# A change to a kernel

A Trainium2 kernel in Tile. Each change is traced through the code before it is run; then its result is given, and at the end why.

## The inputs

From the reference program:

~~~python
D_MODEL = 1024
BATCH = 1
SEQ = 256
DEPTH = 2
GRID_W = 64
HEAD_DIM = 64
A_Q_HEADS = 8
A_KV_HEADS = 2
ROPE_THETA = 10000.0
Q_BLOCK = 128
B_HEADS = 4
WIN_R = 8
WIN_C = 16
C_HEADS = 4
CONV_K = 5
GDN_CHUNK = 64
N_EXPERTS = 32
N_GROUPS = 8
TOP_K = 2
D_EXPERT = 512
DN_ALPHA = (2 * DEPTH) ** 0.25
DN_BETA = (8 * DEPTH) ** -0.25
A_Q_W = A_Q_HEADS * HEAD_DIM
A_KV_W = A_KV_HEADS * HEAD_DIM
B_W = B_HEADS * HEAD_DIM
C_W = C_HEADS * HEAD_DIM
IN_SPLITS = (A_Q_W, A_KV_W, A_KV_W,
             B_W, B_W, B_W,
             C_W, C_W, C_W, C_W,
             C_HEADS, C_HEADS, C_HEADS, C_HEADS,
             3 * D_MODEL)
IN_VALUE_BLOCKS = (2, 5, 8)
D_IN = sum(IN_SPLITS)
kernel_name = "hybrid_gqa_natten_gdn_moe_deepnorm"
F32 = jnp.float32
_drawn_inputs = setup_inputs
def setup_inputs(seed: int = 0) -> dict:
    key = jax.random.key(seed)
    ks = jax.random.split(key, 32)
    D = D_MODEL
    def nrm(k, shape, scale):
        return jax.random.normal(k, shape, F32) * scale
    col_scale = jnp.concatenate([
        jnp.full((n,), DN_BETA if i in IN_VALUE_BLOCKS else 1.0, F32)
        for i, n in enumerate(IN_SPLITS)]) * (D ** -0.5)
    dt = jnp.exp(jax.random.uniform(ks[8], (DEPTH, 2, C_HEADS), F32, math.log(1e-3), math.log(1e-1)))
    return {
        "x": nrm(ks[0], (BATCH, SEQ, D), 1.0),
        "ln0_g": 1.0 + nrm(ks[1], (D,), 0.01),
        "ln0_b": nrm(ks[2], (D,), 0.01),
        "w_in": jax.random.normal(ks[3], (DEPTH, D, D_IN), F32) * col_scale,
        "q_norm_g": 1.0 + nrm(ks[4], (DEPTH, HEAD_DIM), 0.01),
        "k_norm_g": 1.0 + nrm(ks[5], (DEPTH, HEAD_DIM), 0.01),
        "na_rpb": nrm(ks[6], (DEPTH, B_HEADS, 2 * WIN_R - 1, 2 * WIN_C - 1), 0.02),
        "conv_w": nrm(ks[7], (DEPTH, CONV_K, 3 * C_W), CONV_K ** -0.5),
        "A_log": jnp.log(jax.random.uniform(ks[9], (DEPTH, 2, C_HEADS), F32, 1.0, 16.0)),
        "dt_bias": dt + jnp.log(-jnp.expm1(-dt)),
        "gdn_norm_g": 1.0 + nrm(ks[10], (DEPTH, HEAD_DIM), 0.01),
        "w_branch_a": nrm(ks[11], (DEPTH, A_Q_W, D), A_Q_W ** -0.5),
        "w_branch_b": nrm(ks[12], (DEPTH, B_W, D), B_W ** -0.5),
        "w_branch_c": nrm(ks[13], (DEPTH, C_W, D), C_W ** -0.5),
        "w_out": nrm(ks[14], (DEPTH, D, D), DN_BETA * D ** -0.5),
        "ln1_g": 1.0 + nrm(ks[15], (DEPTH, D), 0.01),
        "ln1_b": nrm(ks[16], (DEPTH, D), 0.01),
        "w_router": nrm(ks[17], (D, N_EXPERTS), D ** -0.5),
        "router_bias": nrm(ks[18], (N_EXPERTS,), 0.01),
        "w1": nrm(ks[19], (DEPTH, N_EXPERTS, D, D_EXPERT), D ** -0.5),
        "w3": nrm(ks[20], (DEPTH, N_EXPERTS, D, D_EXPERT), DN_BETA * D ** -0.5),
        "w2": nrm(ks[21], (DEPTH, N_EXPERTS, D_EXPERT, D), DN_BETA * D_EXPERT ** -0.5),
        "ln2_g": 1.0 + nrm(ks[22], (DEPTH, D), 0.01),
        "ln2_b": nrm(ks[23], (DEPTH, D), 0.01),
    }
def setup_inputs(seed=0):
    import zlib
    import numpy as np
    out = dict(_drawn_inputs(seed))
    spreads = {}
    factors = {'ln0_g': 3.529,
     'ln0_b': 3.622,
     'q_norm_g': 8.0,
     'k_norm_g': 8.0,
     'na_rpb': 21.942,
     'gdn_norm_g': 8.0,
     'w_branch_a': 3.1,
     'ln1_g': 3.003,
     'ln1_b': 2.896,
     'ln2_g': 3.489,
     'ln2_b': 3.156}
    for name, (base, spread) in spreads.items():
        noise = np.random.default_rng([zlib.crc32(name.encode()), seed]).standard_normal(out[name].shape)
        drawn = base * np.exp(spread * noise) if base else spread * noise
        out[name] = __import__('jax').numpy.asarray(drawn.astype(out[name].dtype))
    for name, factor in factors.items():
        out[name] = (out[name] * factor).astype(out[name].dtype)
    return out
~~~

## The kernel

This version passes the check below. Parts that the changes do not touch are left out, as marked.

~~~python
import math
from contextlib import ExitStack, contextmanager
import numpy as np
import concourse.bass as bass
import concourse.tile as tile
from concourse import mybir
from concourse._compat import with_exitstack
F32 = mybir.dt.float32
F32R = mybir.dt.float32r
BF16 = mybir.dt.bfloat16
I32 = mybir.dt.int32
AF = mybir.ActivationFunctionType
OP = mybir.AluOpType
AX = mybir.AxisListType
PSUM = bass.MemoryType.PSUM
DRAM = bass.MemoryType.DRAM
D = 1024
S = 256
DEPTH = 2
NE = 32
NG = 8
F = 512
DIN = 5648
ALPHA = (2 * DEPTH) ** 0.25
NR = 15
NL = 7
NW = 4
NU = 4
AHEAD = 5
SPLIT = 3
EVERY = 12, 2
FREED = 1
PRI = 1000
SPRI = 400
XFREE = 'bqk'
RSPAWN, RLAG = "gc0", 7.52
POOL = (1, 2, 5, 13, 14, 15, 17, 18, 21, 23, 50, 62)
LAGS = {
# ... lines 39 to 44 left out
ORDER = ("ga0", "cqk", "cz", "cv", "akv", "aq", "ga1", "bqk", "bv", "gb0", "gb1", "gc0", "gc1")
CAP = 64
BIG = 1e30
TINY = 2.0 ** -126
CONST = {}
def _tie(n):
    i = np.arange(n)
    return np.where(i[None, :] < i[:, None], 0.0, TINY).reshape(1, n * n)
# ... lines 53 to 85 left out
    cols, at = [], 0
# ... lines 87 to 92 left out
_CONSTS = _consts()
KEPT = CONST["l2f"][0]
def bcast(ap, n=128):
    return bass.AP(tensor=ap.tensor, offset=ap.offset, ap=[[0, n]] + [list(x) for x in ap.ap])
@with_exitstack
def kernel_body(ctx: ExitStack, tc: tile.TileContext, a: dict, out: bass.AP):
    nc = tc.nc
    V, G, A, T, SP = nc.vector, nc.gpsimd, nc.scalar, nc.tensor, nc.sync
    cp = ctx.enter_context(tc.tile_pool(name="cp", bufs=1))
    ps = ctx.enter_context(tc.tile_pool(name="ps", bufs=1, space=PSUM))
    dr = ctx.enter_context(tc.tile_pool(name="dr", bufs=2, space=DRAM))
    scope, stacks = {}, {}
    def open_pool(side, name):
        if side in stacks:
            stacks.pop(side).close()
        stacks[side] = ExitStack()
        scope[side] = stacks[side].enter_context(
            tc.tile_pool(name=name + side[0], bufs=1, side=side, reuse_waits="tile"))
    @ctx.callback
    def close_pools():
        for side in ("right", "left"):
            stacks.pop(side).close()
    def pinned():
        return tc.manual_schedule(engines={mybir.EngineType.PE})
    def st(shape, tag, name, bufs=1, dt=F32, side="left"):
        return scope[side].tile(list(shape), dt, tag=tag, name=name, bufs=bufs)
    PLACES = {"X": {}, "B": {"big8": 1024, "cy1": 512, "cs0": 512}, "A": {"qTA": 1024, "gcs": 512, "cy0": 512},
# ... lines 120 to 128 left out
    BANKS = {"acc": 3, "one": 1, "s": 4}
    def bank(tag, name, shape=(128, 512)):
        return ps.tile(list(shape), F32, tag=tag, name=name, bufs=BANKS[tag])
    def tt(eng, o, x, y, op):
        return eng.tensor_tensor(out=o, in0=x, in1=y, op=op).ins
    def ts(eng, o, x, s1, op0, s2=None, op1=None):
        if op1 is None:
            eng.tensor_scalar(out=o, in0=x, scalar1=s1, scalar2=None, op0=op0)
        else:
            eng.tensor_scalar(out=o, in0=x, scalar1=s1, scalar2=s2, op0=op0, op1=op1)
    def stt(o, x, s, y, op0, op1):
        return V.scalar_tensor_tensor(out=o, in0=x, scalar=s, in1=y, op0=op0, op1=op1)
    clock = [0.0]
    def mm(o, l, r, start, stop):
        ins = T.matmul(o, l, r, start=start, stop=stop, skip_group_check=True).ins
        n = int(np.prod(r.shape[1:])) * (4 if r.dtype == F32 else 1)
        clock[0] += (0.66 if l.shape[-1] < 128 and n < 1024 else 1.0) * (n / 2400 + 0.015)
        return ins
    def tp(o, i):
        T.transpose(o, i, ident)
        clock[0] += 0.22
    def split(hi, lo, src, eng=V):
        return A.copy(hi, src).ins, eng.tensor_tensor(out=lo, in0=src, in1=hi.bitcast(F32), op=OP.subtract).ins
    def mm3(o, l, r, start, stop):
        (lh, ll), (rh, rl) = l, r
        mm(o, lh, rh, start, False)
        mm(o, lh, rl, False, False)
        mm(o, ll, rh, False, stop)
    cst = cp.tile([128, KEPT], F32, name="cst")
    def C(n):
        at, k = CONST[n]
        return cst[:, at:at + k] if at < KEPT else scope["cst"][:, at - KEPT:at - KEPT + k]
    def new_unit(x, name):
        return st((128, 1024), x, f"{x}_{name}", NW if x == "w" else NU, dt=F32 if x == "w" else F32R)
# ... lines 163 to 177 left out
    mhalf = cp.tile([128, 16], F32, name="mhalf")
    before, ones = (cp.tile([128, 128], BF16, name=n) for n in ("before", "ones"))
    rbias = cp.tile([128, NE], F32, name="rbias")
    h = cp.tile([128, 2, D], F32, name="h")
    hv = h.rearrange("p t (q k) -> p t k q", k=8)
    def rsqrt(o, x, scale, eps, n):
        with tc.high_priority(offset=PRI):
            ts(V, o, x, scale, OP.mult, eps, OP.add)
            return G.tensor_tensor(out=o, in0=o, in1=mhalf[:, :n], op=OP.pow)
    def bn(t, j, src=None):
        return V.bn_stats(out=scope["stats"][t][:, 6 * j:6 * j + 6],
                          in_=src[j] if src else h[:, t, j * 512:(j + 1) * 512]).ins
    def statistics(t, src=None, eps=1e-5, first=0):
        bs, mv = scope["stats"][t][:, :12], scope["stats"][t][:, 12:16]
        for j in range(first, 2):
            bn(t, j, src)
        V.bn_aggr(out=mv[:, 0:2], in_=bs)
        scope["rsqrt"] = rsqrt(mv[:, 2:3], mv[:, 1:2], 1.0, eps, 1)
        return mv
    def layernorm(t, gg, gb, src=None, eps=1e-5):
        normalise(t, gg, gb, statistics(t, src, eps), src)
    def centred(t, n, gg, mv, src=None):
        hs = h[:, t, n * 512:(n + 1) * 512]
        stt(hs, src[n] if src else hs, mv[:, 0:1], gg[:, n * 512:(n + 1) * 512], OP.subtract, OP.mult)
    def shifted(t, n, gb, mv):
        hs = h[:, t, n * 512:(n + 1) * 512]
        scope["normalised"] = stt(hs, hs, mv[:, 2:3], gb[:, n * 512:(n + 1) * 512], OP.mult, OP.add).ins
    def normalise(t, gg, gb, mv, src=None):
        for n in range(2):
            centred(t, n, gg, mv, src)
        for n in range(2):
            shifted(t, n, gb, mv)
    def stream(srcs, first, beside):
        loaded, ready = [], []
        def load():
            src, name = srcs[len(loaded)]
            k, n = src.shape[1:]
            w = (first.pop("w", None) or new_unit("w", name))[:, :k * n].rearrange("p (k f) -> p k f", k=k)
            SP.dma_start(w, src)
            loaded.append(w)
            beside(len(loaded))
        def cut():
            i = len(ready)
            w, name = loaded[i], srcs[i][1]
            k, n = w.shape[1:]
            u = [(first.pop(x, None) or new_unit(x, name))[:, :k * n].rearrange("p (k f) -> p k f", k=k)
                 for x in ("uh", "ul")]
            with tc.high_priority(offset=SPRI) if i >= SPLIT else ExitStack():
                made = split(u[0], u[1], w, G if i in POOL else V)
            ready.append(u)
            return made
        at = [0]
        def take():
            i = at[0]
            at[0] += 1
            for _ in range(2):
                while len(loaded) < min(len(srcs), i + AHEAD, len(ready) + NW):
                    load()
                while len(ready) < min(len(loaded), i + SPLIT):
                    cut()
            return ready[i]
# ... lines 239 to 241 left out
    def mixer(l, fetch, norm):
        gap, mix, gc, ym, units = scope["mixer"]
        sides, done = [], set()
        def spawn(name, gen, lag=0.0):
            sides.append([clock[0] + lag, name, gen, 0])
        def step(x):
            try:
                lag = next(x[2])
            except StopIteration:
                sides.remove(x)
                done.add(x[1])
                return
            if lag is None:
                lag = LAGS[x[1]][x[3]]
                x[3] += 1
            x[0] = clock[0] + lag
        def pump():
            for x in list(sides):
                if x[0] <= clock[0]:
                    step(x)
        def wait(name):
            while name not in done:
                x = min(sides, key=lambda x: x[0])
                clock[0] = max(clock[0], x[0])
                step(x)
        wi = a["w_in"][l]
        srcs = []
        def want(name, c0, w):
            for u in range(4):
                srcs.append((wi[256 * u:256 * u + 256, c0:c0 + w].rearrange("(k p) f -> p k f", p=128),
                             f"{name}{l}{u}"))
        COLS = {"cqk": (1536, 512), "cz": (2304, 272), "cv": (2048, 256), "akv": (512, 256), "aq": (0, 512),
# ... lines 274 to 279 left out
        NK = {"a": 4, "b": 2, "c": 2}
# ... lines 281 to 291 left out
        at = 0
# ... lines 293 to 306 left out
        def of(n, *shape):
            names = "abcd"[:len(shape)]
            w = where[n][:, :int(np.prod(shape))]
            if len(shape) == 1:
                return w
            return w.rearrange(f"p ({' '.join(names)}) -> p {' '.join(names)}", **dict(zip(names, shape)))
        def free(*gs):
            freed.update(gs)
            fetch_freed(FREED)
        def fetch_freed(n=NR):
            while n and places and places[0] in freed:
                places.pop(0)
                fetch()
                n -= 1
        take, cut = stream(srcs, units, lambda i: fetch_freed(int(len(srcs) - i >= EVERY[0] or i % EVERY[1] == 0)))
        def turn_in(t):
            ts_ = slice(t * 128, (t + 1) * 128)
            for j in range(2):
                b = bank("s", f"tp{l}{t}{j}")
                for k in range(4):
                    tp(b[:, k * 128:(k + 1) * 128], h[:, t, (4 * j + k) * 128:(4 * j + k + 1) * 128])
                bv = b.rearrange("p (k s) -> p k s", k=4)
                scope["turned"] = split(th[:, 4 * j:4 * j + 4, ts_], tl[:, 4 * j:4 * j + 4, ts_], bv)
# ... lines 330 to 344 left out
        def act(k, t=None):
            s = slice(0, S) if t is None else slice(t * 128, (t + 1) * 128)
            return th[:, k, s], tl[:, k, s]
        x8 = lambda ap: ap.rearrange("p (x d) -> p x d", d=64)
        first = scope["rsqrt"].ins
        cw, al, gn, wr = of("cw", 6, 5), of("al", 2, 8), of("gn", 3, 64), of("wr", 8, NE)
# ... lines 351 to 425 left out
        def chan(bs, uh, ul, u, k, m0, n):
            for m in range(n):
                c = slice((m0 + m) * 128, (m0 + m + 1) * 128)
                mm3(bs[m // 2][:, (m % 2) * S:(m % 2 + 1) * S], (uh[:, k, c], ul[:, k, c]),
                    act(2 * u + k), u == 0 and k == 0 and m % 2 == 0, u == 3 and k == 1)
# ... lines 431 to 475 left out
        def key_line(bs):
            for t in range(2):
                A.copy(vA[:, t], bs[t][:, 128:256])
                norm_rope(bs[t][:, :128], t, 2, 1, kA[:, t, :, 0], f"k{l}{t}")
                A.copy(kA[:, t, :, 1], kA[:, t, :, 0])
            yield
            b = bank("s", f"kTA{l}")
            for g_ in range(2):
                for t in range(2):
                    tp(b[:, g_ * 256 + t * 128:g_ * 256 + (t + 1) * 128], kA[:, t, g_].rearrange("p a d -> p (a d)"))
            A.copy(kT.rearrange("p g s -> p (g s)"), b)
# ... lines 487 to 499 left out
        def delta_line(vbank, zb):
# ... lines 501 to 516 left out
            def dh(ap8):
                return ap8.rearrange("p (d h) -> p d h", d=2)[:, :, None, :].to_broadcast([128, 2, 2, 4])
# ... lines 519 to 538 left out
            E = [E01[:, 0], E01[:, 1], E2m[:, 0]]
# ... lines 540 to 565 left out
            for i, (d, tri, lc) in enumerate(((0, "trif", "l2f"), (0, "strf", "l3f"), (1, "trib", "l2b"))):
                R = Rs[i]
# ... lines 568 to 630 left out
            Z = of("big7", 2, 8, 64)
# ... lines 632 to 655 left out
            d1 = dr.tile([16, 128, 16], F32, tag="d1", name=f"d1{l}")
# ... lines 657 to 671 left out
            d2 = dr.tile([2, 16, 128, 16], F32, tag="d2", name=f"d2{l}")
# ... lines 673 to 677 left out
            X = of("big5", 16, 64)
            Y = of("big6", 16, 64)
# ... lines 680 to 686 left out
            def mats(o, lt, rt):
                for x in range(8):
                    for c2 in range(2):
                        p0 = c2 * 64
                        mm(o[p0:p0 + 64, x * 64:x * 64 + 64], lt[p0:p0 + 64, x], rt[p0:p0 + 64, x], True, True)
# ... lines 692 to 734 left out
            def omm(l_, r_, t, c2, col, w):
                mm(ob[c2 * 64:c2 * 64 + 64, t * 256 + col:t * 256 + col + w], l_, r_, c2 not in started, True)
                started.add(c2)
# ... lines 738 to 815 left out
        def scores(heads, name):
            bs = [bank("s", f"s_{name}{hp}") for hp in range(2)]
            for t in range(2):
                for b, (q, k, _) in zip(bs, heads):
                    mm(b[:, t * 256:(t + 1) * 256], q[:, t * 128:(t + 1) * 128], k, True, True)
            return bs
# ... lines 822 to 836 left out
        def turn(pr, name):
            b = bank("s", f"pT_{name}")
            for kt in range(2):
                for t in range(2):
                    tp(b[:, kt * 256 + t * 128:kt * 256 + (t + 1) * 128], pr[:, t, kt * 128:(kt + 1) * 128])
            A.copy(pr.rearrange("p k s -> p (k s)"), b)
            return pr
        def values(br, m, pTs, vs):
            b = bank("s", f"o_{br}{l}{m}")
            for kt in range(2):
                for hp in range(2):
                    mm(b[hp * 64:hp * 64 + 64, :256], vs[hp][:, kt], pTs[hp][:, kt], kt == 0, kt == 1)
            split(yT[br][0][:, m], yT[br][1][:, m], b[:, :256])
# ... lines 850 to 867 left out
        def pair_a(m):
            g_ = m // 2
            return ([(qTA[p:p + 64, m], kT[p:p + 64, g_], None) for p in (0, 64)],
                    [vA[:, :, g_ * 64:g_ * 64 + 64]] * 2)
        bqk, vB = of("qA", 2, 2, S), of("kA", 2, 256)
        def pair_b(m):
            ub = of("ub", 2, 6, 64)
            with tc.issue_after(first):
                G.dma_start(ub, a["rpb"][l][:, 2 * m:2 * m + 2])
            def bias(i):
                return lambda t: ub[:, i, 2 - 2 * t:6 - 2 * t].rearrange("p a b -> p (a b)")
            return ([(bqk[p:p + 64, 0, m], bqk[p:p + 64, 1, m], bias(i)) for i, p in enumerate((0, 64))],
                    [vB[:, :, (2 * m + i) * 64:(2 * m + i) * 64 + 64] for i in range(2)])
        def attention_line():
            while not {"key", "query"} <= done:
                yield 1.0
            yield from attention("a", [lambda m=m: pair_a(m) for m in range(4)])
            while "b" not in done:
                yield 1.24
            yield from attention("b", [lambda m=m: pair_b(m) for m in range(2)])
            free("H")
        gth = {("a", n): mix[:, :, n * 512:(n + 1) * 512] for n in range(2)}
        def projections():
            for i, n in enumerate(ORDER):
# ... lines 892 to 895 left out
                if n == "cqk":
# ... lines 897 to 903 left out
                    conv(1, bs[1])
                elif n == "cz":
                    zb = [bank("acc", f"cz{l}{t}") for t in range(2)]
                    for u in range(4):
                        uh, ul = take()
                        for k in range(2):
                            for t in range(2):
                                mm3(zb[t][:, :272], act(2 * u + k, t), (uh[:, k], ul[:, k]),
                                    u == 0 and k == 0, u == 3 and k == 1)
                            yield
                elif n == "cv":
                    vbank = bank("acc", f"cv{l}")
                    for u in range(4):
# ... lines 917 to 920 left out
                    spawn("delta", delta_line(vbank, zb))
                elif n == "akv":
                    spawn("key", key_line((yield from token_major(n, 256))))
                elif n == "aq":
                    spawn("query", query_line((yield from token_major(n, 512))))
                elif n == "bqk":
                    bs = [bank("acc", f"bqk{l}{i}") for i in range(2)]
                    for u in range(4):
# ... lines 929 to 932 left out
                    for i in range(2):
                        A.copy(bqk[:, i].rearrange("p m s -> p (m s)"), bs[i])
                elif n == "bv":
                    bs = yield from token_major(n, 256)
                    for t in range(2):
# ... lines 938 to 949 left out
        def merge(br):
            nk = NK[br]
            w = 1024 // nk
            for u in range(nk):
                uh, ul = take()
                for t in range(2):
# ... lines 956 to 963 left out
                    if br != "a":
                        tt(G if br == "b" or t else V, mix[:, t, sl], mix[:, t, sl], x, OP.add)
                    if br == "c" and u == 1 and t == 0:
                        turn_mix(0)
                    yield
        def turn_mix(half):
            for k in (4 * half, 4 * half + 2):
                b = bank("s", f"tpm{l}{k}")
                for j in range(2):
                    for t in range(2):
                        tp(b[:, j * 256 + t * 128:j * 256 + (t + 1) * 128], mix[:, t, (k + j) * 128:(k + j + 1) * 128])
                bv = b.rearrange("p (k s) -> p k s", k=2)
                m = slice(k % 4, k % 4 + 2)
                A.mul(mh[half][:, m], bv, 0.5)
                stt(ml[half][:, m], bv, 0.5, mh[half][:, m].bitcast(F32), OP.mult, OP.subtract)
        def project():
            bs = [[bank("one" if t and n else "acc", f"wo{l}{t}{n}") for n in range(2)] for t in range(2)]
            def products(us, u, n, t):
                for k in range(2):
                    kk = 2 * u + k
                    tok = slice(t * 128, (t + 1) * 128)
                    mm3(bs[t][n], (mh[u // 2][:, kk % 4, tok], ml[u // 2][:, kk % 4, tok]), (us[0][:, k], us[1][:, k]), kk == 0, kk == 7)
            for u in range(2):
                for n in range(2):
                    us = take()
                    for t in range(2):
                        products(us, u, n, t)
                        yield
                    if u == 0 and n == 0:
                        turn_mix(1)
                        for i, name in enumerate(("ln1_g", "ln1_b")):
# ... lines 995 to 997 left out
            lgs = []
            fold = gap[:, :NE]
            V.tensor_reduce(out=fold, in_=ident.rearrange("p (j e) -> p e j", e=NE), axis=AX.X, op=OP.add)
            def residual(t, n):
                hs = h[:, t, n * 512:(n + 1) * 512]
                stt(hs, hs, ALPHA, bs[t][n], OP.mult, OP.add)
            def turn_out(t, j):
                b = bank("s", f"hx{l}{t}{j}")
                for k in range(4):
                    tp(b[:, k * 128:(k + 1) * 128], h[:, t, (4 * j + k) * 128:(4 * j + k + 1) * 128])
                A.copy(hx[:, t, 4 * j:4 * j + 4], b.rearrange("p (k s) -> p k s", k=4))
            def logits(t, j):
                if j == 0:
                    lgs.append(bank("s", f"lt{l}{t}"))
                for i in range(4):
                    mm(lgs[t][i * NE:(i + 1) * NE, :128], gwr[:, 4 * j + i], hx[:, t, 4 * j + i], j == 0, j == 1)
            def scaled(t, mv):
                part = gap[:, 64 + t * 128:192 + t * 128]
                copied = A.copy(part, lgs[t][:, :128]).ins
                lgs[t] = bank("s", f"lg{l}{t}")[:, :NE]
                scope["chosen"] = mm(lgs[t], part, fold, True, True)
                stt(lgs[t], lgs[t], mv[:, 2:3], bwr, OP.mult, OP.add)
                A.activation(lgs[t], lgs[t], AF.Exp, scale=-1.0)
                return copied
# ... lines 1022 to 1055 left out
            for i, op in ((0, OP.mult), (1, OP.add)):
                tt(G, hs, hs, mix[:, i, 512:], op)
            scope["logits"] = lgs
        spawn("attention", attention_line())
        for _ in projections():
# ... lines 1061 to 1065 left out
            if br == "c":
                wait("delta")
            for _ in merge(br):
                pump()
        for _ in project():
            pass
        fetch_freed()
    def fetcher(l):
        todo = []
        for e in range(NE + 1):
            if e < NE:
                for i in range(2):
                    for n in ("w1", "w3"):
                        todo.append((a[n][l][e].rearrange("(p k) f -> p k f", k=8)[:, 4 * i:4 * i + 4], f"{n}{l}{e}{i}"))
            if e:
                for i in range(2):
                    todo.append((a["w2"][l][e - 1][256 * i:256 * i + 256].rearrange("(p k) f -> p k f", k=2),
                                 f"w2{l}{e - 1}{i}"))
        got, at, lefts = [], [0], {}
        def left(j):
            return st((128, 2048), f"wl{j}", f"wl{l}{j}{len(got)}")
        def fetch(limit=NR):
            i = len(got)
            if i < min(limit, len(todo)):
                src, name = todo[i]
                right = i % (NR + NL) < NR
                j = i % (NR + NL) - NR
                w = st((128, 2048), "wr", name, NR, side="right") if right else lefts.pop(j, None) or left(j)
                w = w.rearrange("p (k f) -> p k f", k=src.shape[1])
                for k in [slice(0, None)] if i + 1 < len(todo) else [slice(0, 1), slice(1, 2)]:
                    SP.dma_start(w[:, k], src[:, k])
                got.append(w)
        def slab():
            at[0] += 1
            while len(got) < at[0]:
                fetch(at[0])
            return got[at[0] - 1]
        return fetch, slab, lambda js: lefts.update((j, left(j)) for j in js)
    def moe(l, fetch, slab, reserve):
        P, W, X, PT, ops, hid, hidT = {}, {}, {}, {}, {}, {}, {}
        new = {"P": lambda q: st((128, 2, 4, 64), "P", f"P{l}{q}", dt=F32R),
               "W": lambda p: st((128, 2, 2, 64), "W", f"W{l}{p}", 2),
               "PT": lambda p: st((128, 256), "PT", f"PT{l}{p}", dt=F32R),
               "hid": lambda e: st((128, 256), "hid", f"hid{l}{e}"),
               "hidT": lambda e: st((128, 2, 128), "hidT", f"hidT{l}{e}")}
        X[2] = st((128, 8, 2, 64), "xg", f"xg{l}2")
        W[0], W[1], P[0], PT[0] = (new[n](p) for n, p in (("W", 0), ("W", 1), ("P", 0), ("PT", 0)))
        rt = st((128, 288), "rt", f"rt{l}")
        scratch = st((128, 2048), "op", f"rs{l}")
        hid[0], hidT[0] = (new[n](0) for n in ("hid", "hidT"))
        fl = st((128, 1), "fl", f"fl{l}", dt=I32)
        reserve((1, 0, 2, 3))
        hs = [st((128, 2, 8, 128), n, f"{n}{l}", dt=F32R) for n in ("hh", "hl")]
        reserve((4, 5, 6))
        for _ in range(NL):
            fetch(NR + NL)
        def transpose_h(hx, t, name):
            for j in range(2):
                b = bank("s", f"{name}{t}{j}")
                for k in range(4):
                    for i in range(2):
                        mm(b[:, k * 128:(k + 1) * 128], hs[i][:, t, 4 * j + k].bitcast(F32), ident, i == 0, i == 1)
                A.copy(hx[:, 4 * j:4 * j + 4], b.rearrange("p (k s) -> p k s", k=4))
        pin = pinned()
        pin.__enter__()
        yb = [[bank("one" if t and n else "acc", f"my{l}{t}{n}") for n in range(2)] for t in range(2)]
        def start(t, n):
            mm(yb[t][n], ident, h[:, t, n * 512:(n + 1) * 512], True, False)
        with tc.issue_after(scope["chosen"]):
            start(0, 0)
            start(0, 1)
            start(1, 0)
            start(1, 1)
        for j in range(2):
            for t in range(2):
                k = slice(4 * j, 4 * j + 4)
                split(hs[0][:, t, k], hs[1][:, t, k], hv[:, t, k], G)
        comb, pos = (rt[:, 64 * i:64 * i + 64].rearrange("p (t e) -> p t e", t=2) for i in range(2))
        s, sel, loss = (scratch[:, 64 * i:64 * i + 64].rearrange("p (t e) -> p t e", t=2) for i in range(3))
        both = scratch[:, 192:224].bitcast(BF16).rearrange("p (t e) -> p t e", t=2)
        d4 = scratch[:, 256:512].rearrange("p (g i j) -> p g i j", i=4, j=4)
        d8 = scratch[:, 512:640].rearrange("p (t i j) -> p t i j", i=8, j=8)
        sm = rt[:, 128:].rearrange("p (a b) -> p a b", a=10)
        hi, lo = (sm[:, 2 * i:2 * i + 2].rearrange("p a b -> p (a b)").rearrange("p (x c) -> p x c", c=2)
                  for i in range(2))
        m1, ml, gs, ge = (sm[:, 4 + i] for i in range(4))
        r2 = sm[:, 8]
        slotw = r2[:, 12:14]
        for t in range(2):
            ts(V, s[:, t], scope["logits"][t], 1.0, OP.add)
        V.reciprocal(s, s)
        tt(V, sel, s, rbias[:, None, :].to_broadcast([128, 2, NE]), OP.add)
        gv = sel.rearrange("p t (g c) -> p (t g) c", c=4)
        pairs = lambda ap, n: (ap[:, :, None, :].to_broadcast([128, ap.shape[1], n, n]),
                               ap[:, :, :, None].to_broadcast([128, ap.shape[1], n, n]))
        tie = lambda d, n: C("tie").rearrange("p (i j) -> p i j", j=8)[:, None, :n, :n].to_broadcast([128, d.shape[1], n, n])
        tt(V, hi, gv[:, :, 0::2], gv[:, :, 1::2], OP.max)
        tt(V, lo, gv[:, :, 0::2], gv[:, :, 1::2], OP.add)
        tt(V, m1, hi[:, :, 0], hi[:, :, 1], OP.add)
        tt(V, ml, lo[:, :, 0], lo[:, :, 1], OP.max)
        tt(V, gs, m1, ml, OP.max)
        tt(V, d4, *pairs(gv, 4), OP.subtract)
        tt(V, d8, *pairs(gs.rearrange("p (t g) -> p t g", t=2), 8), OP.subtract)
        beaten = tt(V, d8, d8, tie(d8, 8), OP.is_ge)
        V.tensor_reduce(out=ge.rearrange("p (t g) -> p t g", t=2), in_=d8, axis=AX.X, op=OP.max)
        with tc.issue_after(beaten):
            tt(V, d4, d4, tie(d4, 4), OP.is_ge)
        V.tensor_reduce(out=loss.rearrange("p t (g c) -> p (t g) c", c=4), in_=d4, axis=AX.X, op=OP.add)
        stt(both.rearrange("p t (g c) -> p (t g) c", c=4), loss.rearrange("p t (g c) -> p (t g) c", c=4), 1.5,
            ge[:, :, None].to_broadcast([128, 16, 4]), OP.is_lt, OP.is_gt)
        b = bank("s", f"rk{l}")
        mm(b[:, 0:32], before, both[:, 0], True, True)
        mm(b[:, 32:64], ones, both[:, 0], True, False)
        mm(b[:, 32:64], before, both[:, 1], False, True)
        mm(b[:, 64:96], ones, both[:, 0], True, False)
        ranked = mm(b[:, 64:96], ones, both[:, 1], False, True)
        rkv = b[:, 0:64].rearrange("p (t e) -> p t e", t=2)
        stt(pos, rkv, 1.0, both, OP.add, OP.mult)
        pin.__exit__(None, None, None)
        def general():
            flag = nc.values_load(fl[0:1, 0:1], min_val=0, max_val=S)
            with tc.If(flag > CAP):
                hy = st((128, 8, 128), "xg", f"hy{l}")
                w = st((128, 2, 256), "P", f"ow{l}")
                u = st((128, 256), "hid", f"ou{l}")
                over = sm[:, 9, 0:1]
                with tc.For_i(0, NE) as e:
                    def part(n, i):
                        view = "o (k p) f -> p (o k) f" if n == "w2" else "o (p k) f -> p (o k) f"
                        src = a[n][l][bass.ds(e, 1)].rearrange(view, p=128)
                        per = src.shape[2] // 256
                        G.dma_start(w[:, i % 2], src[:, i // per, i % per * 256:i % per * 256 + 256])
                        return w[:, i % 2]
                    for t in range(2):
                        stt(over, pos[:, t, bass.ds(e, 1)], CAP + 0.5, comb[:, t, bass.ds(e, 1)], OP.is_gt, OP.mult)
                        transpose_h(hy, t, f"hy{l}")
                        b1, b3 = (bank("s", f"o{i}{l}{t}") for i in (1, 3))
                        for b, n in ((b1, "w1"), (b3, "w3")):
                            for i in range(16):
                                mm(b[:, i % 2 * 256:i % 2 * 256 + 256], hy[:, i // 2], part(n, i), i == 0, i > 13)
                        for half in range(2):
                            f = slice(half * 256, half * 256 + 256)
                            A.activation(u, b1[:, f], AF.Tanh, scale=0.5)
                            stt(u, u, 1.0, b1[:, f], OP.add, OP.mult)
                            stt(u, u, over, b3[:, f], OP.mult, OP.mult)
                            bt = bank("s", f"ot{l}{t}{half}")
                            for k in range(2):
                                tp(bt[:, k * 128:(k + 1) * 128], u[:, k * 128:(k + 1) * 128])
                            A.copy(u, bt[:, :256])
                            for i in range(8):
                                k, n = i // 4, i % 4
                                mm(yb[t][n // 2][:, n % 2 * 256:n % 2 * 256 + 256], u[:, k * 128:(k + 1) * 128],
                                   part("w2", 8 * half + i), False, False)
        def select(q):
            P[q] = P.get(q) or new["P"](q)
            for t in range(2):
                tt(V, P[q][:, t], pos[:, t, 4 * q:4 * q + 4][:, :, None].to_broadcast([128, 4, 64]),
                   C("slot")[:, None, :].to_broadcast([128, 4, 64]), OP.is_equal)
        def weigh(p):
            W[p] = W.get(p) or new["W"](p)
            for t in range(2):
                tt(G, W[p][:, t], P[p // 2][:, t, p % 2 * 2:p % 2 * 2 + 2].bitcast(F32),
                   comb[:, t, 2 * p:2 * p + 2][:, :, None].to_broadcast([128, 2, 64]), OP.mult)
        def place(p):
            if p % 3 < 2:
                return h[:, p % 3].rearrange("p (k e s) -> p k e s", k=8, e=2)
            return st((128, 8, 2, 64), "xg", f"xg{l}{p}")
        def gather(q, k0):
            for p in (2 * q, 2 * q + 1):
                X[p] = X.get(p) or place(p)
            b = bank("s", f"xg{l}{q}{k0}")
            for k in range(2):
                for i in range(2):
                    for t in range(2):
                        mm(b[:, k * 256:(k + 1) * 256], hs[i][:, t, k0 + k], P[q][:, t].rearrange("p e s -> p (e s)"),
                           k == 0 and t == 0 and i == 0, k == 1 and t == 1 and i == 1)
            bv = b.rearrange("p (k x e s) -> p k x e s", k=2, x=2, e=2)
            for x in range(2):
                (A.copy if x else V.tensor_copy)(X[2 * q + x][:, k0:k0 + 2], bv[:, :, x])
        def transpose_P(p):
            b = bank("s", f"PT{l}{p}")
            for t in range(2):
                tp(b[:, t * 128:(t + 1) * 128], W[p][:, t].rearrange("p e s -> p (e s)"))
            PT[p] = PT.get(p) or new["PT"](p)
            V.tensor_reduce(out=slotw[:, p % 2:p % 2 + 1], in_=b[:, :256], axis=AX.X, op=OP.max)
            ts(V, PT[p], b[:, :256], 0.0, OP.is_gt)
        def up(e):
            b = bank("s", f"h13{l}{e}")
            for half in range(2):
                if e == 0 and half:
                    gather(0, 4)
                    gather(0, 6)
                for i in range(2):
                    w = slab()
                    for k in range(4):
                        for hf in range(2):
                            mm(b[hf * 64:hf * 64 + 64, i * 256:(i + 1) * 256],
                               X[e // 2][:, 4 * half + k, e % 2], w[:, k, hf * 256:(hf + 1) * 256],
                               k == 0 and half == 0 and i == 0, k == 3 and half == 1)
            u = hid[e] = hid.get(e) or new["hid"](e)
            A.activation(u, b[:, :256], AF.Tanh, scale=0.5)
            stt(u, u, 1.0, b[:, :256], OP.add, OP.mult)
            scope["last"] = [tt(V, u, u, b[:, 256:], OP.mult)]
        def transpose_hid(e):
            b = bank("s", f"hT{l}{e}")
            for j in range(2):
                tp(b[:, j * 128:(j + 1) * 128], hid[e][:, j::2])
            hidT[e] = hidT.get(e) or new["hidT"](e)
            scope["last"].append(A.copy(hidT[e].rearrange("p j s -> p (j s)"), b[:, :256]).ins)
        def down(e):
            bs = [bank("s", f"mo{l}{e}{n}") for n in range(1 + (e == NE - 1))]
            bs = [bs[0], bs[-1]]
            for hf in range(2):
                w2 = slab()
                for j in range(2):
                    for n in range(2):
                        mm(bs[n][n * 64:n * 64 + 64], hidT[e][:, j, hf * 64:hf * 64 + 64],
                           w2[:, j, n * 512:(n + 1) * 512], hf == 0 and j == 0, hf == 1 and j == 1)
            p = e // 2
            if e % 2 == 0:
                ops[p] = st((128, 2, 1024), "op", f"op{l}{p}", dt=F32R)
            q = slice(e % 2 * 64, e % 2 * 64 + 64)
            w = slotw[q, p % 2:p % 2 + 1]
            for n in range(2):
                src, (hi, lo) = bs[n][n * 64:n * 64 + 64], (ops[p][q, i, n * 512:(n + 1) * 512] for i in range(2))
                A.activation(hi, src, AF.Copy, scale=w)
                stt(lo, src, w, hi.bitcast(F32), OP.mult, OP.subtract)
        def combine(p):
            for t in range(2):
                for n in range(2):
                    for i in range(2):
                        mm(yb[t][n], PT[p][:, t * 128:(t + 1) * 128], ops[p][:, i, n * 512:(n + 1) * 512],
                           False, i == 1 and p == NE // 2 - 1)
        def expert_step(e):
            q = e // 4 + 1
            more = e < NE and q < NE // 4
            if e < NE:
                if more and e % 4 == 1:
                    select(q)
                if e % 2 == 0 and e:
                    weigh(e // 2)
                up(e)
            if e:
                down(e - 1)
            if more and e % 4 > 1:
                for k0 in (0, 2):
                    gather(q, e % 4 // 3 * 4 + k0)
            if e < NE:
                transpose_hid(e)
            if e and e % 2 == 0:
                combine(e // 2 - 1)
                if e < NE:
                    transpose_P(e // 2)
        with pinned():
            select(0)
            tt(V, comb, s, both, OP.mult)
            V.tensor_reduce(out=r2[:, 8:10], in_=comb, axis=AX.X, op=OP.add)
            V.reciprocal(r2[:, 8:10], r2[:, 8:10])
            tt(V, comb, comb, r2[:, 8:10][:, :, None].to_broadcast([128, 2, NE]), OP.mult)
            ts(V, comb, comb, 0.5 / ALPHA, OP.mult)
            weigh(0)
            V.tensor_reduce(out=r2[:, 10:11], in_=b[:, 64:96], axis=AX.X, op=OP.max)
            V.tensor_copy(fl, r2[:, 10:11])
            gather(0, 0)
            gather(0, 2)
            transpose_P(0)
            for e in range(12):
                expert_step(e)
        general()
        with pinned():
            for e in range(12, NE + 1):
                expert_step(e)
        scope["stats"] = [sm[:, t] for t in range(2)]
        def norm(t, gains):
            layernorm(t, *gains, yb[t], 1e-5 / ALPHA ** 2)
        return norm
    SP.dma_start(h[:, 0], a["x"][0][0:128])
    G.memset(mhalf, -0.5)
    open_pool("right", "w")
    norm = lambda t, gains: layernorm(t, *gains)
    for l in range(DEPTH):
        gains = open_mixer(l)
# ... lines 1348 to 1353 left out
        else:
            SP.dma_start(gains[0], bcast(a["ln2_g"][l - 1]))
            SP.dma_start(gains[1], bcast(a["ln2_b"][l - 1]))
        fetch, slab, reserve = fetcher(l)
        with pinned():
            mixer(l, fetch, lambda t: norm(t, gains))
        open_pool("left", f"e{l}")
        norm = moe(l, fetch, slab, reserve)
    gains = st((128, 2, D), "hh", f"gains{l}")
    gains = [gains[:, 0], gains[:, 1]]
    G.dma_start(gains[0], bcast(a["ln2_g"][l]))
# ... lines 1365 to 1368 left out
_OUTS = [((1, 256, 1024), "float32")]
def _bias_layout(rpb):
# ... lines 1371 to 1374 left out
    dc = np.clip(k[None, :] - q[:, None] + 15, 0, 30)
    got = np.full((DEPTH, 2, 64, 4, 6, 64), -BIG, np.float32)
    for j in range(2):
        for m in range(6):
            dr_ = m + 1 - 3 - j + 7
            for hh in range(4):
                got[:, j, :, hh, m] = np.where(inside[None], rpb[:, hh, dr_][:, dc], np.float32(-BIG))
    return got.reshape(DEPTH, 128, 4, 6, 64)
def kernel(**inputs):
    import concourse.bacc as _bacc
    import concourse.tile as _tile
    from concourse.bass_utils import run_bass_kernel_spmd as _run
    ins = {n: np.ascontiguousarray(v) for n, v in inputs.items()}
    ins["rpb"] = _bias_layout(ins.pop("na_rpb"))
    ins["conv_w"] = np.ascontiguousarray(
        ins["conv_w"].reshape(DEPTH, 5, 6, 128).transpose(0, 3, 2, 1))
# ... lines 1391 to 1393 left out
    for n, v in ins.items():
        arrays[f"in_{n}_dram"] = v
        aps[n] = nc.dram_tensor(f"in_{n}_dram", v.shape, mybir.dt.from_np(v.dtype), kind="ExternalInput").ap()
    (shape, dtype), = _OUTS
    out = nc.dram_tensor("out_0_dram", shape, mybir.dt.from_np(np.dtype(dtype)), kind="ExternalOutput").ap()
# ... lines 1399 to 1403 left out
~~~

## The check

Each version is built for the chip and then run in the instruction-level simulator with its race detector on. The run must end, and the outputs must be finite and agree with the reference within bounds. A version can fail by a data race, a semaphore race, a deadlock, NaN or inf, wrong values, a read of memory that it has not written, or a refusal by the build. The simulator fills memory that was never written with NaN and refuses most reads of bytes that still belong to an earlier tile. Tile gives a tile its slot at its first write; tiles of one tag take their slots in the order in which the code first writes them, while other ready work may be reordered; a deadlock over slots is found when the kernel is built.

## Change 1, to the kernel above

~~~diff
--- before.py
+++ after.py
@@ -1081,44 +1081,52 @@
                 for i in range(2):
                     todo.append((a["w2"][l][e - 1][256 * i:256 * i + 256].rearrange("(p k) f -> p k f", k=2),
                                  f"w2{l}{e - 1}{i}"))
+        todo.insert(NR, todo.pop(0))
         got, at, lefts = [], [0], {}
         def left(j):
-            return st((128, 2048), f"wl{j}", f"wl{l}{j}{len(got)}")
+            return st((128, 2048), j if j == "op" else f"wl{j}", f"wl{l}{j}{len(got)}")
         def fetch(limit=NR):
             i = len(got)
             if i < min(limit, len(todo)):
                 src, name = todo[i]
-                right = i % (NR + NL) < NR
-                j = i % (NR + NL) - NR
-                w = st((128, 2048), "wr", name, NR, side="right") if right else lefts.pop(j, None) or left(j)
+                j = (i if i < NR else i - 1) % (NR + NL) - NR
+                if i == NR:
+                    w = lefts.pop("op", None) or left("op")
+                elif j < 0:
+                    w = st((128, 2048), "wr", name, NR, side="right")
+                else:
+                    w = lefts.pop(j, None) or left(j)
                 w = w.rearrange("p (k f) -> p k f", k=src.shape[1])
                 for k in [slice(0, None)] if i + 1 < len(todo) else [slice(0, 1), slice(1, 2)]:
                     SP.dma_start(w[:, k], src[:, k])
                 got.append(w)
         def slab():
+            i = at[0]
             at[0] += 1
-            while len(got) < at[0]:
-                fetch(at[0])
-            return got[at[0] - 1]
+            while len(got) <= max(i, NR):
+                fetch(i + 1)
+            return got[NR if i == 0 else i - 1 if i <= NR else i]
         return fetch, slab, lambda js: lefts.update((j, left(j)) for j in js)
     def moe(l, fetch, slab, reserve):
         P, W, X, PT, ops, hid, hidT = {}, {}, {}, {}, {}, {}, {}
         new = {"P": lambda q: st((128, 2, 4, 64), "P", f"P{l}{q}", dt=F32R),
-               "W": lambda p: st((128, 2, 2, 64), "W", f"W{l}{p}", 2),
+               "W": lambda p: st((128, 2, 2, 64), "W", f"W{l}{p}"),
                "PT": lambda p: st((128, 256), "PT", f"PT{l}{p}", dt=F32R),
                "hid": lambda e: st((128, 256), "hid", f"hid{l}{e}"),
                "hidT": lambda e: st((128, 2, 128), "hidT", f"hidT{l}{e}")}
         X[2] = st((128, 8, 2, 64), "xg", f"xg{l}2")
-        W[0], W[1], P[0], PT[0] = (new[n](p) for n, p in (("W", 0), ("W", 1), ("P", 0), ("PT", 0)))
+        W[0], PT[0], P[0] = (new[n](0) for n in ("W", "PT", "P"))
+        part_h = lambda n: st((128, 2, 8, 128), n, f"{n}{l}", dt=F32R)
+        hs = [part_h("hh")]
         rt = st((128, 288), "rt", f"rt{l}")
-        scratch = st((128, 2048), "op", f"rs{l}")
-        hid[0], hidT[0] = (new[n](0) for n in ("hid", "hidT"))
+        scratch = [st((128, n), x, f"rs{x}{l}") for x, n in (("hid", 256), ("hidT", 256), ("sc", 128))]
         fl = st((128, 1), "fl", f"fl{l}", dt=I32)
-        reserve((1, 0, 2, 3))
-        hs = [st((128, 2, 8, 128), n, f"{n}{l}", dt=F32R) for n in ("hh", "hl")]
-        reserve((4, 5, 6))
-        for _ in range(NL):
-            fetch(NR + NL)
+        scope["pad"] = st((128, 128), "pad", f"pad{l}")
+        reserve(("op", 0, 1, 2))
+        hs.append(part_h("hl"))
+        reserve((3, 4, 5, 6))
+        for _ in range(NL + 1):
+            fetch(NR + NL + 1)
         def transpose_h(hx, t, name):
             for j in range(2):
                 b = bank("s", f"{name}{t}{j}")
@@ -1141,10 +1149,10 @@
                 k = slice(4 * j, 4 * j + 4)
                 split(hs[0][:, t, k], hs[1][:, t, k], hv[:, t, k], G)
         comb, pos = (rt[:, 64 * i:64 * i + 64].rearrange("p (t e) -> p t e", t=2) for i in range(2))
-        s, sel, loss = (scratch[:, 64 * i:64 * i + 64].rearrange("p (t e) -> p t e", t=2) for i in range(3))
-        both = scratch[:, 192:224].bitcast(BF16).rearrange("p (t e) -> p t e", t=2)
-        d4 = scratch[:, 256:512].rearrange("p (g i j) -> p g i j", i=4, j=4)
-        d8 = scratch[:, 512:640].rearrange("p (t i j) -> p t i j", i=8, j=8)
+        s, sel, loss = (scratch[0][:, 64 * i:64 * i + 64].rearrange("p (t e) -> p t e", t=2) for i in range(3))
+        both = scratch[0][:, 192:224].bitcast(BF16).rearrange("p (t e) -> p t e", t=2)
+        d4 = scratch[1].rearrange("p (g i j) -> p g i j", i=4, j=4)
+        d8 = scratch[2].rearrange("p (t i j) -> p t i j", i=8, j=8)
         sm = rt[:, 128:].rearrange("p (a b) -> p a b", a=10)
         hi, lo = (sm[:, 2 * i:2 * i + 2].rearrange("p a b -> p (a b)").rearrange("p (x c) -> p x c", c=2)
                   for i in range(2))
@@ -1186,7 +1194,7 @@
             flag = nc.values_load(fl[0:1, 0:1], min_val=0, max_val=S)
             with tc.If(flag > CAP):
                 hy = st((128, 8, 128), "xg", f"hy{l}")
-                w = st((128, 2, 256), "P", f"ow{l}")
+                w = st((128, 256), "W", f"ow{l}")
                 u = st((128, 256), "hid", f"ou{l}")
                 over = sm[:, 9, 0:1]
                 with tc.For_i(0, NE) as e:
@@ -1194,8 +1202,8 @@
                         view = "o (k p) f -> p (o k) f" if n == "w2" else "o (p k) f -> p (o k) f"
                         src = a[n][l][bass.ds(e, 1)].rearrange(view, p=128)
                         per = src.shape[2] // 256
-                        G.dma_start(w[:, i % 2], src[:, i // per, i % per * 256:i % per * 256 + 256])
-                        return w[:, i % 2]
+                        G.dma_start(w, src[:, i // per, i % per * 256:i % per * 256 + 256])
+                        return w
                     for t in range(2):
                         stt(over, pos[:, t, bass.ds(e, 1)], CAP + 0.5, comb[:, t, bass.ds(e, 1)], OP.is_gt, OP.mult)
                         transpose_h(hy, t, f"hy{l}")
@@ -1305,6 +1313,9 @@
                 if e % 2 == 0 and e:
                     weigh(e // 2)
                 up(e)
+            if e % 2 and e > 1:
+                combine((e - 3) // 2)
+                transpose_P(e // 2)
             if e:
                 down(e - 1)
             if more and e % 4 > 1:
@@ -1312,10 +1323,8 @@
                     gather(q, e % 4 // 3 * 4 + k0)
             if e < NE:
                 transpose_hid(e)
-            if e and e % 2 == 0:
+            if e == NE:
                 combine(e // 2 - 1)
-                if e < NE:
-                    transpose_P(e // 2)
         with pinned():
             select(0)
             tt(V, comb, s, both, OP.mult)
~~~

### Trace

1. The hunks, in order.
 - `todo.insert(NR, todo.pop(0))`: load 0 moves to list position 15.
 - `left`, `fetch`, `slab`: position 15 goes to tag `op`; the others use `(i if i < NR else i - 1) % 22 - 15`; `slab` remaps the index.
 - `W`: 2 buffers become 1, and `W[1]` is no longer made early.
 - Tile creation order changes: `hh` comes earlier. `scratch` is now three tiles in tags `hid`, `hidT` and a new `sc`. A new `pad` tile appears. `op` is reserved. There are 8 fetches instead of 7.
 - `s, sel, loss, both, d4, d8` move onto the new scratch tiles.
 - `general`: `w` becomes `[128, 256]` in tag `W` instead of `[128, 2, 256]` in `P`.
 - `expert_step`: `combine` and `transpose_P` move from even e to odd e, before `down`; the last `combine` stays at e = 32.

2. List order. After pop and insert, positions 0..14 hold old loads 1..15, position 15 holds old load 0, and positions from 16 on are unchanged. `slab` returns `got[15]` for i = 0, `got[i - 1]` for 1..15 and `got[i]` from 16. So i = 1 gives `got[0]` = old 1, i = 15 gives `got[14]` = old 15, and i = 16 gives old 16. The last is i = 191 of 192 loads (32·4 + 32·2). Every weight reaches its intended matmul.

3. Can the `slab` loop spin? `while len(got) <= max(i, NR): fetch(i + 1)` does nothing when `len(got) >= i + 1`, so at i = 0 it would spin for 1 to 15 entries. The mixer ends in `fetch_freed()`, whose helper tries up to 15 places, and `moe` then calls `fetch(NR + NL + 1)` 8 times. With 15 fetched earlier the count is 23; any count of at least 8 passes 15. The code that fills `places` is partly left out; the unchanged `fetch_freed` drives it. At i = 23 the loop calls `fetch(24)` with 23 entries and appends one. It ends.

4. Slots. i = 0..14 use `wr`; i = 15 uses `op`; i = 16..22 give j = 0..6, all reserved; i = 23 gives 22 % 22 − 15 = −15, so `wr`. i = 38 gives j = 0, a second tile of `wl0`, whose first was read at slab 16. i = 191 gives 190 % 22 − 15 = −1, so `wr`. Right loads total 15·9 = 135, the same as before. Load 23 needs a `wr` slot, and `got[0]` is read by slab 1. There is no cycle.

5. Tag `op`. Its first tile is load 15, read by the first slab in `up(0)`. The next is `ops[0]`, first written in `down(0)` at e = 1. PE is pinned with `up(0)` before it, so the slot frees in time. Both are 8 KiB per partition.

6. The scratch tiles. s, sel and loss fill columns 0..191 of a 256-wide tile; `both` takes 192:224, which is 32 words or 64 bf16. `d4` needs 16·4·4 = 256 and `d8` needs 2·8·8 = 128. All fit. Does `hid[0]` overwrite `s` or `both` too early? `tt(V, comb, s, both, OP.mult)` is written before `up(0)` and does not depend on `hid`, so `hid[0]` waits for that reader and no loop forms. `hidT[0]` waits only for the `d4` reduction.

7. Schedule of combine and transposes. e = 3: `combine(0)`, `transpose_P(1)`, `down(2)`. e = 11: `combine(4)`, `transpose_P(5)`, `down(10)`. e = 31: `combine(14)`, `transpose_P(15)`, `down(30)`. e = 32: `down(31)`, `combine(15)`. All 16 combines run, with PT 1..15 made here and PT 0 beforehand. `ops[0]` is filled by `down(0)` at e = 1 and `down(1)` at e = 2, before `combine(0)`. `ops[1]` is first written by `down(2)`, after `combine(0)` in PE order, so its one slot is free. `PT[1]` is written after `combine(0)` reads `PT[0]`. The `stop` flag still falls on p = 15.

8. `slotw`. `down(2)` reads column 1, written by `transpose_P(1)` just before it in code. `transpose_P(2)` at e = 5 rewrites column 0, last read by `down(1)` at e = 2. Tile's tracked dependencies order both.

9. One `W` buffer together with one `P` buffer: is there a cycle? `select(2)` at e = 5 needs `P[1]` released. `P[1]` is still read by `weigh(3)`, written at e = 6. `weigh(3)` now needs `W[2]` released, that is `transpose_P(2)`, at e = 5. The pinned PE order puts `transpose_P(2)` at e = 5 ahead of `gather(2, 0)` at e = 6, which needs `select(2)`. The chain is transpose_P(2), weigh(3), select(2), gather(2). VectorE and GpSimd work is not pinned, so `weigh(3)` can go ahead of the blocked `select(2)`. For q = 1: `transpose_P(0)` precedes `expert_step(0)`, then `weigh(1)`, `select(1)`, `gather(1)` at e = 2. For q = 3: `transpose_P(4)` at e = 9, `gather(3)` at e = 10. It closes for each q. Had `transpose_P` come after the gathers, it would have deadlocked.

10. PSUM. `transpose_P` takes one `s` bank between `up` and `down`; its readers are two VectorE ops that need `PT` free, which the preceding `combine` gives. `combine` writes only `yb`, in banks of its own. No later PE work is needed to free an earlier bank.

11. `general`. `w` in tag `W` needs `W[5]` released: `transpose_P(5)` runs at e = 11, before `general()`. `W[6]` comes at e = 12, after. `W` holds 2·2·64 = 256 words, matching `[128, 256]`. One buffer for each DMA and matmul only serializes. `hid` is free after `transpose_hid(11)`.

12. Space on the left. `W` gives back 1024 bytes; `sc` and `pad` add 512 each. The net is zero. `pad` is never written or read, so it never takes a slot; no engine touches it.

13. Addresses shift: `rt` now lies after `hh`. After `moe`, `scope["stats"]` points at `sm` in `rt`; whether the next layer's norm reads it depends on `open_mixer`. Could a tile which that norm needs first lie over `rt`? `open_mixer` is left out, so this overlap stays unresolved. `gains` in tag `hh` at the end follows the last reads of `hs`.

14. Forecast. The printed chains all close. The riskiest new access is `weigh(p)` into the single `W` slot under a single `P` slot; the line `transpose_P(e // 2)` at odd e, ahead of the next even step's gather in PE order, closes it. The leftover risk is a deadlock at build from the shifted layout, or an objection to the unused `pad`. A pass is the likelier result.

Verdict before the run: it passes the check (chance of passing: 77 in 100).

### Result

The version passed the check. It also gave the right result on a Trainium2 chip.

## Why change 1 passed

A near version deadlocked:

~~~text
DeadlockException: Deadlock detected!
Tile W07_4263 (needed by I-4264, InstTensorTensor from kernel.py::133) is waiting for a slot of tag 'W' of pool 'e0l' (bufs=1); all of that tag's slots are held by W06_4108.
Tile ow0_3826 (needed by I-3824, BassTileConditionalBlock from kernel.py::1195) is waiting for a slot of tag 'P' of pool 'e0l' (bufs=1); all of that tag's slots are held by P03_3528.
[cut]
~~~

From that version to this one:

~~~diff
--- before.py
+++ after.py
@@ -1195,5 +1195,5 @@
             with tc.If(flag > CAP):
                 hy = st((128, 8, 128), "xg", f"hy{l}")
-                w = st((128, 2, 256), "P", f"ow{l}")
+                w = st((128, 256), "W", f"ow{l}")
                 u = st((128, 256), "hid", f"ou{l}")
                 over = sm[:, 9, 0:1]
@@ -1203,6 +1203,6 @@
                         src = a[n][l][bass.ds(e, 1)].rearrange(view, p=128)
                         per = src.shape[2] // 256
-                        G.dma_start(w[:, i % 2], src[:, i // per, i % per * 256:i % per * 256 + 256])
-                        return w[:, i % 2]
+                        G.dma_start(w, src[:, i // per, i % per * 256:i % per * 256 + 256])
+                        return w
                     for t in range(2):
                         stt(over, pos[:, t, bass.ds(e, 1)], CAP + 0.5, comb[:, t, bass.ds(e, 1)], OP.is_gt, OP.mult)
~~~

The weakest point is the overflow branch in `general()`, written between `expert_step(11)` and `expert_step(12)`. Its buffer now comes from `w = st((128, 256), "W", f"ow{l}")`. That slot is held by `W[5]`, whose reader `transpose_P(5)` runs at e = 11, ahead of the branch; `W[6]` is first written at e = 12.

The near version kept `ow` in the one-slot tag `P`, and its message names P03 as the holder. `select(3)` fills that tile at e = 9, and `weigh(6)` and `weigh(7)`, written at e = 12 and 14, still read it. `weigh(7)` needs a `W` slot, held by W06 until `transpose_P(6)` at e = 13, which comes after the branch in PE order. So the branch waits for P03, P03 for `weigh(7)`, and `weigh(7)` for `transpose_P(6)`, behind the branch. The message prints two of these waits; the PE link is likely, read from the code.

The kernel before the change also had `ow` in `P`, but `W` had two buffers, so `weigh(6)` and `weigh(7)` could likely both run ahead of the branch and release P03. The deciding rule, one tag's slots given at first write in code order, comes from the check's description; the message reports only which tile waits and which tile holds the slot.

The trace in hindsight. Step 11 decided it: `transpose_P(5)` at e = 11 frees the `W` slot for `ow`. It did not see that leaving `ow` in `P` would close a cycle through P03, and step 14 named the weigh and gather order as the riskiest access instead.

Step 10 is false in "two VectorE ops that need `PT` free": only `ts(V, PT[p], ...)` writes `PT`; the `tensor_reduce` writes `slotw`.

Recounts agree: 192 loads, 135 right loads, 16 combines, zero net space.

Step 3 leaned on the left-out filling of `places`, step 12's "never written or read" on left-out lines too, and step 13 on `open_mixer`. The pass settles the doubts over layout, `pad` and a build deadlock for this version.

To carry over. When a tag drops to one buffer, list every tile of another one-slot tag whose later readers write into it, and check whether a conditional block written between them takes a slot that those readers hold. Here that is `P`, read by `weigh`, which writes `W`, across `general()`.
